# A change to a kernel

A Trainium2 kernel in raw Bass. Each change is traced through the code before it is run; then its result is given, and at the end why.

## The inputs

From the reference program:

~~~python
D_MODEL = 1024
BATCH = 1
SEQ = 256
DEPTH = 2
ROPE_THETA = 10000.0
NORM_EPS = 1e-6
QBLK = 128
NEG = -1e30
A_HEADS = 6
A_HEAD_DIM = 64
A_CONFIGS = ((128, 1), (512, 4), (2048, 16))
B_HEADS = 6
B_NOPE = 64
B_ROPE = 32
B_V = 64
B_Q_LORA = 384
B_KV_LORA = 128
C_HEADS = 4
C_QK = 32
C_V = 2 * C_QK
C_SUBLN_EPS = 1e-5
A_WIDTH = A_HEADS * A_HEAD_DIM
B_WIDTH = B_HEADS * B_V
C_WIDTH = C_HEADS * C_V
MIX_WIDTH = A_WIDTH + B_WIDTH + C_WIDTH
IN_SPLITS = (A_WIDTH, A_WIDTH, A_WIDTH,
             B_Q_LORA, B_KV_LORA, B_ROPE,
             C_HEADS * 2 * C_QK, C_HEADS * 2 * C_QK, C_WIDTH)
IN_COLS = int(sum(IN_SPLITS))
D_FF = 4 * D_MODEL
DEPTH_2 = 4
N_MIXERS = 3
N_RET = len(range(0, DEPTH_2, N_MIXERS))
N_CF = len(range(1, DEPTH_2, N_MIXERS))
N_SC = len(range(2, DEPTH_2, N_MIXERS))
RET_HEADS = 4
RET_DK = D_MODEL // RET_HEADS
RET_VDIM = 2 * D_MODEL
RET_DV = RET_VDIM // RET_HEADS
RET_CHUNK = 128
RET_IN = 2 * D_MODEL + 2 * RET_VDIM
ROPE_BASE = 10000.0
def setup_inputs(seed=0):
    out = dict(first_inputs(seed))
    for name, value in second_inputs(seed + 1).items():
        if name != "x":
            out[name + "_2"] = value
    return out
def setup_inputs(seed=0):
    import zlib
    import numpy as np
    out = dict(_drawn_inputs(seed))
    spreads = {}
    factors = {'mla_q_norm_g': 7.759,
     'mla_kv_norm_g': 3.167,
     'cf_b_pw1_2': 6.71,
     'cf_b_dw_2': 3.241,
     'cf_ln_b_2': 7.594,
     'cf_b_pw2_2': 4.181}
    for name, (base, spread) in spreads.items():
        noise = np.random.default_rng([zlib.crc32(name.encode()), seed]).standard_normal(out[name].shape)
        drawn = base * np.exp(spread * noise) if base else spread * noise
        out[name] = jnp.asarray(drawn.astype(out[name].dtype))
    for name, factor in factors.items():
        out[name] = (out[name] * factor).astype(out[name].dtype)
    return out
~~~

## The kernel

This version passes the check below. Parts that the changes do not touch are left out, as marked.

~~~python
from contextlib import ExitStack
import math
import concourse.bass as bass
from concourse import mybir
F32 = mybir.dt.float32
F32R = mybir.dt.float32r
I32 = mybir.dt.int32
ALU = mybir.AluOpType
ACT = mybir.ActivationFunctionType
AX = mybir.AxisListType
P = 128
D = 1024
S = 256
NT = S // P
KC = D // P
FF = 4 * D
DEPTH1, DEPTH2 = 2, 4
AH, AD = 6, 64
BH, BN, BR, BV = 6, 64, 32, 64
BQ, BKV = 384, 128
CH, CQ, CV = 4, 32, 64
IN_COLS = 3 * AH * AD + BQ + BKV + BR + 2 * CH * 2 * CQ + CH * CV
QA, KA, VA = 0, AH * AD, 2 * AH * AD
CQ0 = 3 * AH * AD
CKV0 = CQ0 + BQ
KR0 = CKV0 + BKV
QC0 = KR0 + BR
KC0 = QC0 + 2 * CH * CQ
VC0 = KC0 + 2 * CH * CQ
GROUPS = (2, 3, 4, 0, 1)
UQ, UKV, MID_TILE, LATE_TILE, OUT_TILE = 6, 7, 8, 10, 12
RH, RDK, RDV = 4, 256, 512
CFK, SCK = 31, 3
EPS, SUB_EPS, LN_EPS = 1e-6, 1e-5, 1e-5
BQD = BN + BR
RING = 4
# ... lines 37 to 43 stand in the diff
STEPS = FF // 256
ROWS = {}
_n = 0
for _name, _count in (("ln1", 2), ("ln2", 2), ("norm", 16), ("gn", 4), ("bpw1", 2), ("wdw", CFK), ("bdw", 1),
                      ("lng", 1), ("lnb", 1), ("wconv", SCK), ("qn", 2), ("kvn", 2), ("subg", 2)):
    ROWS[_name] = _n
    _n += _count
N_ROWS = _n
ROWS_AT = [N_ROWS if c == 0 else ROWS["kvn"] if c < BQ // P else ROWS["qn"] for c in range(KC)]
TWO_PI_PARTS = (6.28125, 0.00193500518798828125, 3.0199159795e-07)
PI_BELOW = 3.1415925
SECTIONS = ([("attn", 0), ("mlp1", 0), ("attn", 1), ("mlpf", 1)]
            + [(k, i) for i, m in enumerate(("ret", "cf", "sc", "ret")) for k in (m, "mlp2")])
TILES = {"attn": 16, "mlp1": 32, "mlpf": 32, "mlp2": 32, "ret": 32, "cf": 12, "sc": 16}
C_MAPS = 2 * CH
B_END = C_MAPS + BH
MAPS = B_END + AH
B_ORDER, A_ORDER = (2, 3, 4, 5, 0, 1), (0, 1, 4, 5, 2, 3)
BLOCKS = 2 + BH + AH // 2
SETS = CH + BH + AH
STAGES, TURN_C = MAPS + 4, 15
FED = {CH: 1, CH + 1: 3, CH + 2: 4, CH + 3: 5, CH + 4: 6, CH + 5: 7}
C_FED, B23_B45_FED, B01_FED, A01_FED, A45_FED, A23_FED = 2, 3, 4, 5, 6, 7
SC_UP = (0, 3, 7, 10)
SC_OUT = (6, 13, 14, 15)
def times(n, kinds):
    return {k: n for k in kinds.split()}
ALL = "attn mlp1 mlpf mlp2 ret cf sc"
MLP = "mlp1 mlpf mlp2"
POST = "mlp2 ret cf sc"
class Section:
    def __init__(self, index):
        self.kind, self.layer = SECTIONS[index]
        self.index = index
        self.tile0 = sum(TILES[k] for k, _ in SECTIONS[:index])
        self.tiles = TILES[self.kind]
    def slot(self, c):
        return (self.tile0 + c) % RING
    def fill(self, c, i=0):
        return i + (self.tile0 + c) // RING
class Stage:
    def __init__(self, sem, incs):
        self.sem = sem
        self.base = [sum(incs.get(k, 0) for k, _ in SECTIONS[:i]) for i in range(len(SECTIONS) + 1)]
    def at(self, sec, n):
        v = n + self.base[sec.index]
        return max(v, 0) if isinstance(v, int) else v
class Chain:
    def __init__(self, eng, sem):
        self.eng, self.sem, self.n = eng, sem, 0
# ... lines 94 to 100 left out
def build(nc, a, out):
    ctx = ExitStack()
    with ctx:
        def sb(name, shape, dt=F32):
            return ctx.enter_context(nc.sbuf_tensor(name, shape, dt))
        def sem(name):
            return ctx.enter_context(nc.semaphore(name))
# ... lines 108 to 117 left out
        arena = sb("arena", [P, 16384])
# ... lines 119 to 127 left out
        z_even = sb("z_even", [P, 4, 2, Z_LEN])
# ... lines 129 to 169 left out
        cz = region(2048, KC, CFK - 1 + S + 2)
# ... lines 171 to 175 left out
        z_odd = region(13824, 4, 2, Z_LEN)
# ... lines 177 to 232 left out
        lat_T = Stage(sem("lat_T"), {"attn": 2})
        lat_hi = Stage(sem("lat_hi"), {"attn": 4})
        lat_lo = Stage(sem("lat_lo"), {"attn": 4})
        lat_ss = Stage(sem("lat_ss"), {"attn": 1})
        lat_rs = Stage(sem("lat_rs"), {"attn": 1})
        uq_ready = Stage(sem("uq_ready"), {"attn": 1})
        ukv_ready = Stage(sem("ukv_ready"), {"attn": 1})
        q_half = Stage(sem("q_half"), {"attn": 2})
        kv_half = Stage(sem("kv_half"), {"attn": 2})
        rope_done = Stage(sem("rope_done"), {"ret": 2 * RH})
        late_k = Stage(sem("late_k"), {"attn": 1})
        rope_c = Stage(sem("rope_c"), {"attn": 1})
        rope_b = Stage(sem("rope_b"), {"attn": 1})
        rope_a = Stage(sem("rope_a"), {"attn": 1})
        rope_a_late = Stage(sem("rope_a_late"), {"attn": 1})
        qkT_ready = Stage(sem("qkT_ready"), {"attn": BLOCKS})
        qkT_sb = Stage(sem("qkT_sb"), {"attn": BLOCKS})
        scores_ready = Stage(sem("scores_ready"), {"attn": MAPS})
        max_ready = Stage(sem("max_ready"), {"attn": MAPS})
        probs_ready = Stage(sem("probs_ready"), {"attn": MAPS})
        norm_done = Stage(sem("norm_done"), {"attn": MAPS})
        pT_ready = Stage(sem("pT_ready"), {"attn": SETS})
        pT_sb = Stage(sem("pT_sb"), {"attn": SETS})
        sub_sq = Stage(sem("sub_sq"), {"attn": 1})
        pv_ready = Stage(sem("pv_ready"), {"attn": CH + (BH + AH) // 2})
        pv_sb = Stage(sem("pv_sb"), {"attn": CH})
        sub_ss = Stage(sem("sub_ss"), {"attn": 1})
        sub_rs = Stage(sem("sub_rs"), {"attn": 1})
        sub_done = Stage(sem("sub_done"), {"attn": 1})
        qk_low = Stage(sem("qk_low"), {"ret": 2 * RH})
        qk_sum = Stage(sem("qk_sum"), {"ret": 2 * RH})
        cs_scaled = Stage(sem("cs_scaled"), {"ret": 1})
        cs_turned = Stage(sem("cs_turned"), {"ret": 1})
        cs_sb = Stage(sem("cs_sb"), {"ret": 1})
        decay_in = Stage(sem("decay_in"), {"ret": 16})
        ret_scores = Stage(sem("ret_scores"), {"ret": RH})
        ret_decayed = Stage(sem("ret_decayed"), {"ret": RH})
        ret_pv = Stage(sem("ret_pv"), {"ret": RH})
        gn_var = Stage(sem("gn_var"), {"ret": RH, "cf": 2})
        gn_rs = Stage(sem("gn_rs"), {"ret": RH, "cf": 2})
        gn_shift = Stage(sem("gn_shift"), {"ret": RH, "cf": 2})
        y_normed = Stage(sem("y_normed"), {"ret": RH, "cf": 2})
        y_gated = Stage(sem("y_gated"), {"ret": RH})
# ... lines 276 to 283 stand in the diff
        conv_T = Stage(sem("conv_T"), {"cf": 3})
        silu_done = Stage(sem("silu_done"), {"cf": 8})
        out_first = Stage(sem("out_first"), {"cf": 3})
        bias_in = Stage(sem("bias_in"), {"cf": 16})
        hh_ready = Stage(sem("hh_ready"), {"cf": 4})
        gates_sb = Stage(sem("gates_sb"), {"sc": 8})
        z_done = Stage(sem("z_done"), {"sc": 4})
        y_ready = Stage(sem("y_ready"), {"sc": 4})
        first_g_in, first_T, first_ready = sem("first_g_in"), sem("first_T"), sem("first_ready")
        first_hi, first_lo = sem("first_hi"), sem("first_lo")
        x_in, ident_in, rope_in, masks_in = [sem(f"x_in{t}") for t in range(NT)], sem("ident_in"), sem("rope_in"), sem("masks_in")
        rows_in, pos_in, lam_in, inv_in = sem("rows_in"), sem("pos_in"), sem("lam_in"), sem("inv_in")
        rowsT, gains_ready = sem("rowsT"), sem("gains_ready")
        angle_ready, sin_ready, lam_sum, lam_exp = sem("angle_ready"), sem("sin_ready"), sem("lam_sum"), sem("lam_exp")
        halves_ready = sem("halves_ready")
        vec_step, pool_step, act_step = sem("vec_step"), sem("pool_step"), sem("act_step")
        stored = sem("stored")
        sections = [Section(i) for i in range(len(SECTIONS))]
        pairs = [(sections[i - 1] if i else None, sec) for i, sec in enumerate(sections)]
        def gain(name, index, c):
            r = ROWS[name] + index
            return gcol[:, c, r:r + 1]
        def xT_bank(sec, c, t):
            if sec.index == 0 and t == 1:
                return ps[:, 2 + c // 4, c % 4 * P:(c % 4 + 1) * P]
            return ps[:, 4 + c // 2, c % 2 * S + t * P:c % 2 * S + (t + 1) * P]
        def up_bank(k):
            return 6 - 2 * (k % 2)
        def norm_gain(sec, c):
            return first_g[:, c:c + 1] if sec.index == 0 else gain(*norm_of(sec), c)
        def before_cf(sec):
            return sec.index + 1 < len(sections) and sections[sec.index + 1].kind == "cf"
        def half_step(v, k):
            return v[:, k % 2, :, k // 2 * P:(k // 2 + 1) * P]
        def z_pair(j):
            return z_odd if j % 2 else z_even
        def conv_at(c, h=0):
            return c + 1 - (c > VEC_CHUNK) + 3 * h
        def two(v):
            return v.rearrange("p (a b) -> p a b", a=2)
        def map_at(s):
            return s if 0 <= s < MAPS else None
        def block_of(m):
# ... lines 327 to 420 left out
                for g in (4, 5, 6, 7):
                    for h in range(2):
                        yield w[h, :, :, 512 * g:512 * g + 512]
                for n in range(2 * RH):
                    c = n % 2 * D + n // 2 * RDK
                    yield w_qk[:, :, c:c + RDK]
                for g in (8, 9, 10, 11):
                    for h in range(2):
                        yield w[h, :, :, 512 * g:512 * g + 512]
                yield from down_tiles(a["ret_w_out_2"][l // 3], 2 * D)
            elif sec.kind == "cf":
                w = a["cf_w_pw1_2"][0].rearrange("(c p) n -> p c n", p=P)
                for n in range(8):
                    c = (n % 2) * D + (n // 2) * 256
                    yield w[:, :, c:c + 256]
                yield from down_tiles(a["cf_w_pw2_2"][0], D)
            elif sec.kind == "sc":
                w = a["sc_w_in_2"][0].rearrange("(c p) n -> p c n", p=P)
                outs = list(down_tiles(a["sc_w_out_2"][0], D))
                for n in range(16):
                    if n in SC_OUT:
                        yield outs[SC_OUT.index(n)]
                    else:
                        j = max(i for i in range(4) if SC_UP[i] <= n)
                        c = (n - SC_UP[j]) * D + j * 256
                        yield w[:, :, c:c + 256]
        def down_tiles(w, k):
            for s in range(k // 256):
                yield w[256 * s:256 * s + 256, :].rearrange("(c p) n -> p c n", p=P)
        block = ctx.enter_context(nc.Block())
        @block.sync
        def _(sp):
            def load(sec, c, view):
                slot = sec.slot(c)
                sp.wait_ge(lo_ready[slot], sec.fill(c))
                n = view.shape[1] * view.shape[2]
                dst = w_raw[:, slot, 0:n].rearrange("p (c n) -> p c n", c=view.shape[1])
                sp.dma_start(dst, view).then_inc(raw_in[slot], 16)
            def load_constants():
                for dst, src, s in (*row_loads,
                                    (pos_i[:], a["positions_2"][0].rearrange("(t p) -> p t", p=P), pos_in),
                                    (s_inv, a["c_invfreq"].to_broadcast([P, 128]), inv_in),
                                    (lam_rows[:].rearrange("p l n -> p (l n)"), a["diff_lambda"].rearrange("(o l) a b -> o (l a b)", o=1).to_broadcast([P, DEPTH1 * 4 * CQ]), lam_in),
# ... lines 464 to 476 stand in the diff
                    c = slice(h * 512, (h + 1) * 512)
                    sp.wait_ge(x_half.sem, x_half.at(last, 2 * t + h + 1))
                    sp.dma_start(out[0, t * P:(t + 1) * P, c], x[:, t, c]).then_inc(stored, 16)
            sp.wait_ge(stored, 32 * NT)
        @block.tensor
        def _(pe):
            def tile_ready(sec, c):
                slot = sec.slot(c)
                pe.wait_ge(lo_ready[slot], sec.fill(c) + 1)
                return slot
            def three(dst, lh, ll, rh, rl, start, stop):
                pe.matmul(dst, lh, rh, start=start, stop=False)
                pe.matmul(dst, lh, rl, start=False, stop=False)
                return pe.matmul(dst, ll, rh, start=False, stop=stop)
            def keep_busy(bank, n):
                for _ in range(n):
                    pe.matmul(ps[:, bank, 0:S], ident[:], masks[:, 0, 0:S], start=True, stop=True)
            def feed_x(prev, sec, t):
                if t == 1 and sec.index > 0:
                    pe.wait_ge(xT_lo.sem, xT_lo.at(sec, KC))
                for h in range(2):
                    if prev is not None:
                        pe.wait_ge(x_half.sem, x_half.at(prev, 2 * t + h + 1))
                    for c in range(4 * h, 4 * h + 4):
                        ins = pe.transpose(xT_bank(sec, c, t), x[:, t, c * P:(c + 1) * P], ident[:])
                        if c % 2:
                            ins.then_inc(xT_ready.sem, 1)
            def slow_feed(prev, sec):
                return prev is not None and prev.kind == "mlpf"
            def wide_part(sec, c, t, kc, n, wsl, bank, off, start, stop):
                slot = sec.slot(c)
                pe.wait_ge(xT_lo.sem, xT_lo.at(sec, 8 * t + kc + 1))
                return three(ps[:, bank, off:off + n], xT_h[:, kc, t * P:(t + 1) * P], xT_l[:, kc, t * P:(t + 1) * P],
                             w_hi[:, slot, wsl], w_lo[:, slot, wsl], start, stop)
            def very_first_group(sec):
                for h in range(2):
                    for t in range(NT):
                        for kl in range(4):
                            if h == 0 and kl == 0:
                                pe.wait_ge(first_lo, 1)
                            elif h == 1 or kl == 2:
                                tile_ready(sec, h)
                            ins = wide_part(sec, h, t, 4 * h + kl, 512, slice(kl * 512, (kl + 1) * 512), t, 0,
# ... lines 520 to 938 left out
                pe.wait_ge(qk_sum.sem, qk_sum.at(sec, 2 * RH))
                pv(0)
                pv(1)
                group(10)
                pv(2)
                pv(3)
                def turn_y(k, bank):
                    pe.wait_ge(y_gated.sem, y_gated.at(sec, k // 2 + 1))
                    for c in range(2):
                        for t in range(NT):
                            ins = pe.transpose(ps[:, bank, c * S + t * P:c * S + (t + 1) * P],
                                               ry[:, t, (2 * k + c) * P:(2 * k + c + 1) * P], ident[:])
                    ins.then_inc(feed_T.sem, 1)
                pe.wait_ge(evac_a.sem, evac_a.at(sec, 7))
                turn_y(0, 0)
                turn_y(1, 1)
                group(11)
                pe.wait_ge(y_normed.sem, y_normed.at(sec, RH))
                turn_y(2, 4)
                pe.wait_ge(feed_lo.sem, feed_lo.at(sec, 2))
                slot = tile_ready(sec, 24)
                for t in range(NT):
                    if t == 1:
                        pe.wait_ge(evac_a.sem, evac_a.at(sec, 8))
                    for cc in range(2):
                        for h in range(2):
                            ins = down_part(slot, 0, cc, t, h, cc == 0, False)
                ins.then_inc(used[slot], 1)
                for k in range(3, 8):
                    if k > 3:
                        pe.wait_ge(feed_lo.sem, feed_lo.at(sec, k - 1))
                    turn_y(k, 4 + k % 2)
                    down(sec, k - 2, 22 + k)
                last_downs(sec, 6, 30, then)
            def cf(prev, sec, then):
                first_ups(prev, sec)
                turn_ups(sec, 0, cwide, lambda: pe.wait_ge(wu_sb.sem, wu_sb.at(sec, 1)))
                turn_scales(sec)
                def conv(c, tok=slice(0, S)):
                    bank = c % 4
                    if c == 0:
                        pe.wait_ge(taps_ready, 1)
                    if tok.start > 0:
# ... lines 982 to 989 stand in the diff
                                            z_pair(c // 2)[:, g, c % 2, 4 * r + tok.start:4 * r + tok.stop], start=r == 0, stop=r == TAP_SETS - 1)
                    ins.then_inc(conv_e.sem, 1)
                def back(c, t):
                    return pe.transpose(ps[:, 4 + 2 * t + c // 4, (c % 4) * P:(c % 4 + 1) * P], ccv[:, c, t * P:(t + 1) * P], ident[:])
                def back_late(t):
                    for c in range(4, KC):
                        ins = back(c, t)
                    ins.then_inc(conv_T.sem, 1)
                up(sec, 6, 2, lambda: turn_ups(sec, 1, cwide, lambda: pe.wait_ge(wu_sb.sem, wu_sb.at(sec, 2))))
                up(sec, 7, 3)
                conv(0)
                conv(1)
                pe.wait_ge(glu_done.sem, glu_done.at(sec, 1))
                up(sec, 4, 4)
                up(sec, 5, 5)
                pe.wait_ge(glu_done.sem, glu_done.at(sec, 2))
                up(sec, 6, 6)
                up(sec, 7, 7)
                conv(2)
                conv(4)
                conv(5, slice(0, P))
                pe.wait_ge(glu_done.sem, glu_done.at(sec, 4))
                conv(6, slice(0, P))
                conv(7, slice(0, P))
                pe.wait_ge(conv_a.sem, conv_a.at(sec, conv_at(2)))
                pe.wait_ge(conv_v.sem, conv_v.at(sec, 1))
                for t in range(NT):
                    for c in range(4):
                        ins = back(c, t)
                    if t == 0:
                        ins.then_inc(conv_T.sem, 1)
                pe.wait_ge(conv_a.sem, conv_a.at(sec, conv_at(7)))
                back_late(0)
                conv(5, slice(P, S))
                conv(6, slice(P, S))
                def turn_half(t, k):
                    for f in range(2):
                        ins = pe.transpose(ps[:, 4 + 2 * t + k % 2, k // 2 * S + f * P:k // 2 * S + (f + 1) * P],
                                           ch[:, t, (2 * k + f) * P:(2 * k + f + 1) * P], ident[:])
                    ins.then_inc(feed_T.sem, 1)
                def out_half(t, k):
                    slot = tile_ready(sec, 8 + k)
                    pe.wait_ge(feed_lo.sem, feed_lo.at(sec, 4 * t + k + 1))
# ... lines 1033 to 1050 left out
                pe.wait_ge(conv_a.sem, conv_a.at(sec, conv_at(5, 1)))
                out_half(0, 0)
                pe.wait_ge(conv_a.sem, conv_a.at(sec, conv_at(7, 1)))
# ... lines 1054 to 1101 left out
        def _(act):
            def prepare(sec, c):
                if sec.tile0 + c + AHEAD >= N_TILES:
                    return
                slot, fill = sec.slot(c + AHEAD), sec.fill(c + AHEAD)
                act.wait_ge(raw_in[slot], fill * 16 + 16)
                act.wait_ge(used[slot], fill)
                act.activation(w_hi[:, slot, :], w_raw[:, slot, :], ACT.Copy).then_inc(hi_ready[slot], 1)
            def prepare_first():
                act.wait_ge(raw_in[0], 16)
                act.activation(w_hi[:, 0, 0:TW // 2], w_raw[:, 0, 0:TW // 2], ACT.Copy).then_inc(first_hi, 1)
                act.activation(w_hi[:, 0, TW // 2:TW], w_raw[:, 0, TW // 2:TW], ACT.Copy).then_inc(hi_ready[0], 1)
            def prepare_half(sec, c, i):
# ... lines 1115 to 1117 left out
                if i == 0:
                    act.wait_ge(raw_in[slot], fill * 16 + 16)
                    act.wait_ge(used[slot], fill)
                    act.activation(w_hi[:, slot, part], w_raw[:, slot, part], ACT.Copy)
                else:
                    act.activation(w_hi[:, slot, part], w_raw[:, slot, part], ACT.Copy).then_inc(hi_ready[slot], 1)
# ... lines 1124 to 1152 left out
            def feed_x(sec, t):
                for c in range(KC):
                    if c % 2 == 0:
                        act.wait_ge(xT_ready.sem, xT_ready.at(sec, 4 * t + (2 * (c // 4) + 2 if sec.index == 0 and t == 1 else c // 2 + 1)))
                    act.activation(xT_h[:, c, t * P:(t + 1) * P], xT_bank(sec, c, t), ACT.Copy,
                                   scale=norm_gain(sec, c)).then_inc(xT_hi.sem, 1)
            def begin(prev, sec):
                for t in range(NT):
                    if prev is not None and not (prev.kind == "cf" and t == 0):
                        sum_added(prev, t)
                    if sec is None:
                        continue
# ... lines 1165 to 1188 left out
            def mlp(prev, sec):
# ... lines 1190 to 1197 left out
                for k in range(2):
                    act.wait_ge(uT_ready.sem, uT_ready.at(sec, k + 1))
                    act.activation(u_h[:, k, :, :].rearrange("p a b -> p (a b)"), ps[:, 4 + k, :], ACT.Copy).then_inc(feed_hi.sem, 1)
# ... lines 1201 to 1203 left out
                for k in range(2, STEPS):
                    act.wait_ge(used[sec.slot(2 * k - 2)], sec.fill(2 * k - 2) + 1)
                    act.wait_ge(sum_done.sem, sum_done.at(sec, k - 3))
                    act.activation(two(ulow[:, k % 2, :]), ps[:, up_bank(k):up_bank(k) + 2, S:2 * S], ACT.Copy).then_inc(low_sb.sem, 1)
# ... lines 1208 to 1212 left out
                    act.activation(u_h[:, k % 2, :, :].rearrange("p a b -> p (a b)"), sq[:, k % 2, :], ACT.Copy).then_inc(feed_hi.sem, 1)
                    prepare(sec, 2 * k)
            def evac(sec, g, n=512):
# ... lines 1216 to 1218 left out
                if sec.kind == "attn":
                    c = 512 * GROUPS[g]
                    ins = act.activation(pr[:, 0, c:c + n], ps[:, b, 0:n], ACT.Copy, scale=rstd[:, 0:1])
                elif g < 8:
                    ins = act.activation(rv[:, 0, 512 * g:512 * g + 512], ps[:, b, :], ACT.Copy, scale=rstd[:, 0:1])
# ... lines 1224 to 1234 left out
            def attn(prev, sec):
# ... lines 1236 to 1253 left out
                for c in range(4):
                    act.wait_ge(lat_T.sem, lat_T.at(sec, c // 2 + 1))
                    act.activation(u_h[:, c // 2, c % 2, :], ps[:, 4 + c // 2, (c % 2) * S:(c % 2 + 1) * S], ACT.Copy,
# ... lines 1257 to 1261 left out
                for t in range(NT):
# ... lines 1263 to 1266 left out
                    for h in range(2):
                        n = BH * BQD // 2
                        ins = act.activation(qb[:, t, :, :].rearrange("p h d -> p (h d)")[:, h * n:(h + 1) * n],
                                             ps[:, (2, 0)[t] + h, 0:n], ACT.Copy, scale=lrs[:, t:t + 1])
                    ins.then_inc(q_half.sem, 1)
                def block_out(m):
# ... lines 1273 to 1277 left out
                    act.activation(qkT[0:d, b % 2, :], ps[0:d, 4, :], ACT.Copy).then_inc(qkT_sb.sem, 1)
                for s in range(STAGES):
                    if block_at(s) is not None:
                        block_out(block_at(s))
                    if s == TURN_C:
                        act.wait_ge(feed_T.sem, feed_T.at(sec, 1))
                        act.activation(u_h[:, 0, :, :].rearrange("p a b -> p (a b)"), ps[:, 4, :], ACT.Copy,
                                       scale=gain("subg", sec.layer, 0)).then_inc(feed_hi.sem, 1)
                    m = map_at(s - 3)
                    if ends_set(m):
# ... lines 1288 to 1291 left out
                        act.activation(pT[:, e % 3, :], ps[:, 6, 0:384], ACT.Copy).then_inc(pT_sb.sem, 1)
# ... lines 1293 to 1302 left out
                    if m is not None and m >= C_MAPS and m % 2:
# ... lines 1304 to 1307 left out
                        act.activation(pair_out(i)[0], ps[:, 7, 0:S], ACT.Copy).then_inc(feed_hi.sem, 1)
# ... lines 1309 to 1313 left out
                    if s == 11:
                        act.wait_ge(late_k.sem, late_k.at(sec, 1))
                        act.activation(pr[:, 0, 512:VA], ps[:, 0, 0:256], ACT.Copy, scale=rstd[:, 0:1]).then_inc(evac_a.sem, 1)
                    if s == 15:
                        act.wait_ge(used[sec.slot(LATE_TILE + 1)], sec.fill(LATE_TILE + 1) + 1)
                        act.activation(pr[:, 0, VA:1024], ps[:, 2, 0:256], ACT.Copy, scale=rstd[:, 0:1]).then_inc(evac_a.sem, 1)
# ... lines 1320 to 1326 left out
            def ret(prev, sec):
# ... lines 1328 to 1338 left out
                for g in range(1, 4):
                    evac(sec, g - 1)
                    prepare(sec, 2 * g)
                    if g == 2:
                        act.wait_ge(cs_turned.sem, cs_turned.at(sec, 1))
                        act.activation(csT.rearrange("p a b -> p (a b)"), ps[:, 4, :], ACT.Copy).then_inc(cs_sb.sem, 1)
# ... lines 1345 to 1347 left out
                for n in range(2 * RH):
                    act.wait_ge(used[sec.slot(8 + n)], sec.fill(8 + n) + 1)
                    act.wait_ge(qk_sum.sem, qk_sum.at(sec, n - 1))
                    act.activation(qk_lows[:, n % 2, :, :], ps[:, up_bank(n):up_bank(n) + 2, S:2 * S], ACT.Copy).then_inc(qk_low.sem, 1)
# ... lines 1352 to 1356 left out
                prepare(sec, 19)
                prepare(sec, 20)
                evac(sec, 9, 512)
                norm(0)
                norm(1)
                prepare(sec, 21)
                evac(sec, 10, 512)
                prepare(sec, 22)
                def high(k):
                    act.wait_ge(feed_T.sem, feed_T.at(sec, k + 1))
                    if k >= 2:
                        act.wait_ge(used[sec.slot(24 + k - 2)], sec.fill(24 + k - 2) + 1)
                    for c in range(2):
                        g = 2 * (sec.layer // 3) + (2 * k + c) // 8
                        ins = act.activation(u_h[:, k % 2, c, :], ps[:, k if k < 2 else 4 + k % 2, c * S:(c + 1) * S], ACT.Copy,
                                             scale=gain("gn", g, (2 * k + c) % 8))
                    ins.then_inc(feed_hi.sem, 1)
                high(0)
                high(1)
                norm(2)
                norm(3)
                prepare(sec, 23)
                prepare(sec, 24)
                evac(sec, 11, 512)
                for k in range(2, 8):
                    high(k)
                    prepare(sec, 23 + k)
            def cf(prev, sec):
                def conv_out(c, h=0, tok=slice(0, S)):
                    act.wait_ge(conv_e.sem, conv_e.at(sec, conv_at(c, h)))
                    act.activation(ccv[:, c, tok], ps[:, c % 4, tok], ACT.Identity, bias=gain("bdw", 0, c)).then_inc(conv_a.sem, 1)
                begin(prev, sec)
                for t in range(NT):
                    if t == 0:
                        act.wait_ge(wu_ready.sem, wu_ready.at(sec, 1))
                    else:
                        act.wait_ge(used[sec.slot(1)], sec.fill(1) + 1)
                    act.wait_ge(rstd_ready.sem, rstd_ready.at(sec, t + 1))
                    act.activation(cwide[:, t, :], ps[:, t, :], ACT.Copy, scale=rstd[:, t:t + 1]).then_inc(wu_sb.sem, 1)
                    if t == 0:
                        prepare(sec, 0)
                act.wait_ge(scale_rows.sem, scale_rows.at(sec, 1))
                act.activation(cf_scale, ps[:, 3, 0:S], ACT.Copy).then_inc(scale_sb.sem, 1)
# ... lines 1400 to 1406 stand in the diff
                        act.wait_ge(gate_scaled.sem, gate_scaled.at(sec, j))
                    act.wait_ge(glu_done.sem, glu_done.at(sec, j - 1))
                    for f in range(2):
                        c = 2 * j + f
                        src = csg[:, j % 2, f, :] if j else ps[:, 5, f * S:(f + 1) * S]
                        ins = act.activation(csg[:, j % 2, f, :], src, ACT.Sigmoid,
                                             bias=gain("bpw1", 1, c))
                    ins.then_inc(sig_ready.sem, 1)
                    if j == 3:
                        act.activation(st[:, 8:9], mhalf[:, 0:1], ACT.Silu)
# ... lines 1417 to 1434 stand in the diff
                                   bias=gshift[:, t:t + 1]).then_inc(y_normed.sem, 1)
                def high(t, k):
                    n = 4 * t + k
                    act.wait_ge(feed_T.sem, feed_T.at(sec, n + 3 if k < 2 else n + 1))
                    if t == 1:
                        act.wait_ge(feed_lo.sem, feed_lo.at(sec, k + 1))
                    for f in range(2):
                        c = 2 * k + f
                        ins = act.activation(half_step(csl, k)[:, f, :], ps[:, 4 + 2 * t + k % 2, k // 2 * S + f * P:k // 2 * S + (f + 1) * P],
                                             ACT.Silu, scale=gain("lng", 0, c), bias=gain("lnb", 0, c))
                    ins.then_inc(silu_done.sem, 1)
                    act.wait_ge(silu_done.sem, silu_done.at(sec, n + 1))
                    if t == 1 and k < 3:
                        act.wait_ge(out_first.sem, out_first.at(sec, k + 1))
                    elif t == 1:
                        act.wait_ge(acc_ready.sem, acc_ready.at(sec, 2))
                    act.activation(half_step(u_h, k), half_step(csl, k), ACT.Copy).then_inc(feed_hi.sem, 1)
                conv_out(5, 1, slice(P, S))
                norm(0)
                conv_out(6, 1, slice(P, S))
                high(0, 0)
                high(0, 1)
                conv_out(7, 1, slice(P, S))
                act.dma_start(cbias, a["cf_b_pw2_2"].to_broadcast([P, D])).then_inc(bias_in.sem, 16)
                high(0, 2)
                high(0, 3)
                norm(1)
                for k in range(3):
                    high(1, k)
                sum_added(sec, 0)
                high(1, 3)
                prepare(sec, 9)
                prepare(sec, 10)
            def sc(prev, sec):
                def high(k):
                    act.wait_ge(y_ready.sem, y_ready.at(sec, k + 1))
                    if k >= 2:
                        act.wait_ge(used[sec.slot(SC_OUT[k - 2])], sec.fill(SC_OUT[k - 2]) + 1)
                    act.activation(u_h[:, k % 2, :, :], sy[:, k % 2, :, :], ACT.Copy).then_inc(feed_hi.sem, 1)
                begin(prev, sec)
                for t in range(NT):
                    if t == 0:
                        act.wait_ge(wu_ready.sem, wu_ready.at(sec, 1))
# ... lines 1478 to 1480 left out
                    act.activation(swide[:, t, :], ps[:, t, :], ACT.Copy, scale=rstd[:, t:t + 1]).then_inc(wu_sb.sem, 1)
# ... lines 1482 to 1485 left out
                act.activation(sc_scale, ps[:, 3, 0:S], ACT.Copy).then_inc(scale_sb.sem, 1)
                for n in range(15):
                    if n > 0 and n != SC_OUT[1]:
                        prepare(sec, n)
                    if n in SC_OUT:
                        continue
                    j = max(i for i in range(4) if SC_UP[i] <= n)
                    q = n - SC_UP[j]
                    if q < 2:
# ... lines 1495 to 1501 left out
                        act.activation(dst[:, j % 2, :, :].rearrange("p a b -> p (a b)"), ps[:, 4 + (3 * j + q) % 4, :],
                                       ACT.Copy).then_inc(gates_sb.sem, 1)
# ... lines 1504 to 1511 left out
            act.activation(st[:, 9:10], mhalf[:, 0:1], ACT.Copy)
# ... lines 1513 to 1591 left out
        def _(vec):
            step = Chain(vec, vec_step)
            tt, ts, stt = vec.tensor_tensor, vec.tensor_scalar, vec.scalar_tensor_tensor
            def prepare(sec, c):
                if sec.tile0 + c + AHEAD < N_TILES:
                    slot = sec.slot(c + AHEAD)
                    vec.wait_ge(hi_ready[slot], sec.fill(c + AHEAD) + 1)
                    tt(w_lo[:, slot, :], w_raw[:, slot, :], w_hi[:, slot, :].bitcast(F32), ALU.subtract).then_inc(lo_ready[slot], 1)
# ... lines 1600 to 1665 left out
            def begin(prev, sec):
                for t in range(NT):
                    if prev is not None and not (prev.kind == "cf" and t == 0):
                        add(prev, t)
                    if sec is None:
                        continue
# ... lines 1672 to 1987 left out
                gate(0)
                gate(1)
                prepare(sec, 21)
                prepare(sec, 22)
                def low(k):
                    vec.wait_ge(feed_hi.sem, feed_hi.at(sec, k + 1))
                    for c in range(2):
                        g = 2 * (sec.layer // 3) + (2 * k + c) // 8
                        ins = stt(u_l[:, k % 2, c, :], ps[:, k if k < 2 else 4 + k % 2, c * S:(c + 1) * S], gain("gn", g, (2 * k + c) % 8),
                                  u_h[:, k % 2, c, :].bitcast(F32), ALU.mult, ALU.subtract)
                    ins.then_inc(feed_lo.sem, 1)
                statistics(2)
                statistics(3)
                low(0)
                low(1)
                shift(2)
                shift(3)
                gate(2)
                prepare(sec, 23)
                prepare(sec, 24)
                gate(3)
                for k in range(2, 8):
                    low(k)
                    prepare(sec, 23 + k)
            def cf(prev, sec):
                vec.wait_ge(feed_lo.sem, feed_lo.at(prev, STEPS))
                vec.memset(cz[:, :, 0:CFK - 1], 0.0)
                vec.memset(cz[:, :, CFK - 1 + S:], 0.0)
                begin(prev, sec)
                prepare(sec, 0)
                def glu(j):
                    both = cf_scale.unsqueeze(1).to_broadcast([P, 2, S])
                    linear = cz[:, 2 * j:2 * j + 2, CFK - 1:CFK - 1 + S]
                    if j == 0:
                        vec.wait_ge(uT_ready.sem, uT_ready.at(sec, 2))
                    else:
                        vec.wait_ge(scale_sb.sem, scale_sb.at(sec, 1))
                        vec.wait_ge(used[sec.slot(2 * j + 1)], sec.fill(2 * j + 1) + 1)
                        tt(csg[:, j % 2, :, :], ps[:, 4 + (2 * j + 1) % 4, :].rearrange("p (c n) -> p c n", c=2), both, ALU.mult).then_inc(gate_scaled.sem, 1)
                        step.link(tt(linear, ps[:, 4 + 2 * j % 4, :].rearrange("p (c n) -> p c n", c=2), both, ALU.mult))
                    vec.wait_ge(sig_ready.sem, sig_ready.at(sec, j + 1))
                    for f in range(2):
                        c = 2 * j + f
# ... lines 2031 to 2042 stand in the diff
                    for k in range(first, last):
                        src, w = cz[:, c, k:k + S], gain("wdw", k, c)
                        if k == 0:
                            ins = ts(ccv[:, c, :], src, w, gain("bdw", 0, c), ALU.mult, ALU.add)
                        else:
                            ins = stt(ccv[:, c, :], src, w, ccv[:, c, :], ALU.mult, ALU.add)
                        if k == CFK - 1:
                            ins.then_inc(conv_v.sem, 1)
                        else:
                            step.link(ins)
                prepare(sec, 1)
                glu(0)
# ... lines 2055 to 2067 stand in the diff
                    vec.wait_ge(conv_T.sem, conv_T.at(sec, t + 2))
                    step.link(vec.bn_stats(bns[:, 2 * t + 1, :], ps[:, 5 + 2 * t, :]))
                    vec.bn_aggr(mv[:, t, :], bns[:, 2 * t:2 * t + 2, :].rearrange("p a b -> p (a b)")).then_inc(gn_var.sem, 1)
                def shift(t):
                    vec.wait_ge(gn_rs.sem, gn_rs.at(sec, t + 1))
                    stt(gshift[:, t:t + 1], mv[:, t:t + 1, 0], -1.0, grs[:, t:t + 1], ALU.mult, ALU.mult).then_inc(gn_shift.sem, 1)
                def low(t, k):
                    vec.wait_ge(feed_hi.sem, feed_hi.at(sec, 4 * t + k + 1))
                    tt(half_step(u_l, k), half_step(csl, k), half_step(u_h, k).bitcast(F32), ALU.subtract).then_inc(feed_lo.sem, 1)
                statistics(0)
                shift(0)
                prepare(sec, 6)
                prepare(sec, 7)
                low(0, 0)
                low(0, 1)
                low(0, 2)
                low(0, 3)
                statistics(1)
                shift(1)
                prepare(sec, 8)
                for k in range(3):
                    low(1, k)
                vec.wait_ge(bias_in.sem, bias_in.at(sec, 16))
                add(sec, 0)
                low(1, 3)
                prepare(sec, 9)
                prepare(sec, 10)
            def sc(prev, sec):
                def low(k):
                    vec.wait_ge(feed_hi.sem, feed_hi.at(sec, k + 1))
                    tt(u_l[:, k % 2, :, :], sy[:, k % 2, :, :], u_h[:, k % 2, :, :].bitcast(F32), ALU.subtract).then_inc(feed_lo.sem, 1)
                vec.wait_ge(feed_lo.sem, feed_lo.at(prev, STEPS))
                vec.memset(sz[:, :, :, 0:SCK - 1], 0.0)
                begin(prev, sec)
                prepare(sec, 0)
                prepare(sec, 1)
                for j in range(4):
                    h = SC_UP[j] + 2
                    if j > 0:
                        for c in range(SC_UP[j], h):
                            prepare(sec, c)
                    both = [P, 2, S]
                    vec.wait_ge(scale_sb.sem, scale_sb.at(sec, 1))
                    vec.wait_ge(gates_sb.sem, gates_sb.at(sec, 2 * j + 2))
# ... lines 2112 to 2186 left out
~~~

## The check

Each version is built for the chip and then run in the instruction-level simulator with its race detector on. The run must end, and the outputs must be finite and agree with the reference within bounds. A version can fail by a data race, a semaphore race, a deadlock, NaN or inf, wrong values, a read of memory that it has not written, or a refusal by the build. The simulator fills memory that was never written with NaN and refuses most reads of bytes that still belong to an earlier tile.

## Change 1, to the kernel above

~~~diff
--- before.py
+++ after.py
@@ -37,7 +37,7 @@
 Z_LEN, TAP_SETS = 284, 8
 Z_COPIES = ((0, 0), (1, 0), (2, 1), (3, 1), (0, 2), (1, 3), (3, 2), (2, 3),
             (2, 0), (3, 0), (0, 1), (1, 1), (1, 2), (0, 3), (2, 2), (3, 3))
-Z_ACT = (8, 12, 12, 6)
+Z_ACT = {0: 8, 3: 6}
 AHEAD = 3
 VEC_CHUNK = 3
 TW = 2048
@@ -276,8 +276,9 @@
         sig_ready = Stage(sem("sig_ready"), {"cf": 4})
         glu_done = Stage(sem("glu_done"), {"cf": 4})
         taps_sorted, taps_in, taps_ready = sem("taps_sorted"), sem("taps_in"), sem("taps_ready")
-        z_act = Stage(sem("z_act"), {"cf": 4})
-        z_vec = Stage(sem("z_vec"), {"cf": 4})
+        z_act = Stage(sem("z_act"), {"cf": 2})
+        z_vec = Stage(sem("z_vec"), {"cf": 2})
+        z_in = sem("z_in")
         conv_e = Stage(sem("conv_e"), {"cf": KC + 2})
         conv_a = Stage(sem("conv_a"), {"cf": KC + 2})
         conv_v = Stage(sem("conv_v"), {"cf": 1})
@@ -464,13 +465,24 @@
                                     (rope[:], a["c_rope"], rope_in), (masks[:], a["c_masks"], masks_in)):
                     with nc.allow_non_contiguous_dma(reason="256 positions"):
                         sp.dma_start(dst, src).then_inc(s, 16)
+            def strips(sec, j):
+                sp.wait_ge(glu_done.sem, glu_done.at(sec, j + 1))
+                if j == 2:
+                    sp.wait_ge(conv_e.sem, conv_e.at(sec, conv_at(1)))
+                n = 1 if 2 * j + 1 == VEC_CHUNK else 2
+                for t, g in Z_COPIES:
+                    sp.dma_start(z_pair(j)[32 * t:32 * t + 32, g, 0:n, :], cz[32 * g:32 * g + 32, 2 * j:2 * j + n, t:t + Z_LEN]).then_inc(z_in, 16)
             for sec in sections:
                 for c, view in enumerate(tiles_of(sec)):
+                    if sec.kind == "cf" and c == 11:
+                        strips(sec, 1)
                     if sec.index == 0 and c < NT:
                         sp.dma_start(x[:, c, :], a["x"][0, c * P:(c + 1) * P, :]).then_inc(x_in[c], 16)
                     load(sec, c, view)
                     if sec.index == 0 and c == AHEAD:
                         load_constants()
+                if sec.kind == "cf":
+                    strips(sec, 2)
             last = sections[-1]
             for t in range(NT):
                 for h in range(2):
@@ -982,8 +994,11 @@
                         pe.wait_ge(conv_a.sem, conv_a.at(sec, conv_at(c)))
                     elif c >= 4 and c - 4 != VEC_CHUNK:
                         pe.wait_ge(conv_a.sem, conv_a.at(sec, conv_at(c - 4)))
-                    pe.wait_ge(z_act.sem, z_act.at(sec, c // 2 + 1))
-                    pe.wait_ge(z_vec.sem, z_vec.at(sec, c // 2 + 1))
+                    if c // 2 in Z_ACT:
+                        pe.wait_ge(z_act.sem, z_act.at(sec, 1 + c // 6))
+                        pe.wait_ge(z_vec.sem, z_vec.at(sec, 1 + c // 6))
+                    else:
+                        pe.wait_ge(z_in, 16 * len(Z_COPIES) * (c // 2))
                     for r in range(TAP_SETS):
                         for g in range(4):
                             ins = pe.matmul(ps[32 * g:32 * g + 32, bank, tok], tap_w[:, g, c, r, :],
@@ -1400,7 +1415,8 @@
                 for j in range(4):
                     if j > 0:
                         prepare(sec, 2 * j)
-                    prepare(sec, 2 * j + 1)
+                    if j < 3:
+                        prepare(sec, 2 * j + 1)
                     if j == 0:
                         act.wait_ge(uT_ready.sem, uT_ready.at(sec, 2))
                     else:
@@ -1417,18 +1433,20 @@
                     if j == 1:
                         conv_out(0)
                         conv_out(1)
+                    if j not in Z_ACT:
+                        continue
                     act.wait_ge(glu_done.sem, glu_done.at(sec, j + 1))
-                    if j >= 2:
-                        act.wait_ge(conv_e.sem, conv_e.at(sec, conv_at(2 * j - 3 if 2 * j - 3 != VEC_CHUNK else 2 * j - 4)))
-                    n = 1 if 2 * j + 1 == VEC_CHUNK else 2
+                    if j == 3:
+                        act.wait_ge(conv_e.sem, conv_e.at(sec, conv_at(2)))
                     for t, g in Z_COPIES[:Z_ACT[j]]:
-                        ins = act.activation(z_pair(j)[32 * t:32 * t + 32, g, 0:n, :], cz[32 * g:32 * g + 32, 2 * j:2 * j + n, t:t + Z_LEN], ACT.Copy)
+                        ins = act.activation(z_pair(j)[32 * t:32 * t + 32, g, :, :], cz[32 * g:32 * g + 32, 2 * j:2 * j + 2, t:t + Z_LEN], ACT.Copy)
                     ins.then_inc(z_act.sem, 1)
                 conv_out(2)
                 conv_out(4)
-                prepare(sec, 8)
+                prepare(sec, 7)
                 for c in (5, 6, 7):
                     conv_out(c, 0, slice(0, P))
+                prepare(sec, 8)
                 def norm(t):
                     act.wait_ge(gn_shift.sem, gn_shift.at(sec, t + 1))
                     act.activation(two(ch[:, t, :]), ps[:, 4 + 2 * t:6 + 2 * t, :], ACT.Identity, scale=grs[:, t:t + 1],
@@ -2031,12 +2049,13 @@
                         src = linear[:, f, :] if j else ps[:, 4, f * S:(f + 1) * S]
                         ins = stt(linear[:, f, :], src, gain("bpw1", 0, c), csg[:, j % 2, f, :], ALU.add, ALU.mult)
                     ins.then_inc(glu_done.sem, 1)
+                    if j not in Z_ACT:
+                        return
                     vec.wait_ge(glu_done.sem, glu_done.at(sec, j + 1))
-                    if j >= 2:
-                        vec.wait_ge(conv_e.sem, conv_e.at(sec, conv_at(2 * j - 3 if 2 * j - 3 != VEC_CHUNK else 2 * j - 4)))
-                    n = 1 if 2 * j + 1 == VEC_CHUNK else 2
+                    if j == 3:
+                        vec.wait_ge(conv_e.sem, conv_e.at(sec, conv_at(2)))
                     for t, g in Z_COPIES[Z_ACT[j]:]:
-                        ins = vec.tensor_copy(z_pair(j)[32 * t:32 * t + 32, g, 0:n, :], cz[32 * g:32 * g + 32, 2 * j:2 * j + n, t:t + Z_LEN])
+                        ins = vec.tensor_copy(z_pair(j)[32 * t:32 * t + 32, g, :, :], cz[32 * g:32 * g + 32, 2 * j:2 * j + 2, t:t + Z_LEN])
                     ins.then_inc(z_vec.sem, 1)
                 def taps(first, last):
                     c = VEC_CHUNK
@@ -2055,13 +2074,13 @@
                 prepare(sec, 2)
                 prepare(sec, 3)
                 glu(1)
-                taps(0, 12)
+                taps(0, 15)
                 prepare(sec, 4)
                 glu(2)
-                taps(12, 22)
+                taps(15, 27)
                 prepare(sec, 5)
                 glu(3)
-                taps(22, CFK)
+                taps(27, CFK)
                 def statistics(t):
                     vec.wait_ge(conv_T.sem, conv_T.at(sec, t + 1))
                     vec.bn_stats(bns[:, 2 * t, :], ps[:, 4 + 2 * t, :])
~~~

### Trace

1. Hunks in order.
 - `Z_ACT = {0: 8, 3: 6}`: pairs 1 and 2 lose their engine copies.
 - Stages: `z_act` and `z_vec` shrink to 2 per cf; one plain semaphore `z_in` is added.
 - Sync queue: `strips(sec, j)` issues 16 DMAs from `cz` into `z_pair(j)`; j=1 comes before tile 11's load and j=2 after it.
 - PE `conv`: waits on `z_act`/`z_vec` for pairs 0 and 3, and on `z_in` for pairs 1 and 2.
 - ACT: `prepare(sec, 7)` moves behind `conv_out(4)`, and `prepare(sec, 8)` behind the three half `conv_out` calls. The copy loop is skipped for j=1,2.
 - VectorE `glu`: returns early for j=1,2, before its `glu_done` wait and copies.
 - Taps are resplit 0-15, 15-27, 27-31.

2. Stage counts. `z_act.at(sec, 1 + c // 6)` gives 1 for c=0,1 and 2 for c=6,7. Each engine increments once for j=0 and once for j=3, making 2, which equals the new `{"cf": 2}`. For c=2, `z_in` must reach 16*16*1 = 256; for c=4,5 it must reach 512. The DMAs add 16 each, so 256 per strip set. There is one cf section in SECTIONS (index 1 of ret, cf, sc, ret), so no base is needed. The totals agree.

3. Bounds and operands of the strips. `cz` has CFK - 1 + S + 2 = 288 columns; the largest slice is t=3, 3:287, which fits. For j=1, 2*1+1 = 3 = VEC_CHUNK, so n=1 and only chunk 2 is copied; j=2 copies chunks 4 and 5. Z_COPIES holds all 16 (t, g) pairs. Source and destination are SBUF with 32 partitions in dim 0, which a DMA can address. Both sides have the shape [32, n, 284].

4. Is z_even overwritten too early by strips(2)? Readers of pair 0 are conv(0) and conv(1). `sp.wait_ge(conv_e.sem, conv_e.at(sec, conv_at(1)))` waits for 2, the count conv(1) posts. That closes it. For z_odd at j=3, both engines wait for conv_at(2) = 3, posted by conv(2), the only PE reader of pair 1 since chunk 3 belongs to VectorE. Closed as well.

5. Could the sync queue deadlock? strips(1) stops before load(11), with tiles 8 to 10 already issued. It needs glu_done 2, which needs tile 3 used and sig_ready 2; neither needs tile 11. load(11) needs tile 7's low part, VectorE `prepare(sec, 4)`, after taps(0, 15). Its high part comes from ACT's prepare(4) at j=2, after conv_out(0) and conv_out(1), which need only pair 0. strips(2) needs glu_done 3, which needs tile 5 used; up(5) on PE stands before conv(2). conv(2) then waits for 256, already issued. ACT's late prepare(7) handles tile 10, loaded before strips(1), and prepare(8) handles tile 11. VectorE asks for these only after statistics(0) and statistics(1). No cycle appears.

6. What goes with the block removed from `glu`? The old body ran `vec.wait_ge(glu_done.sem, glu_done.at(sec, j + 1))` for every j, immediately after the `stt` that increments glu_done. In the new body `if j not in Z_ACT: return` stands ahead of that wait, so glu(1) and glu(2) end without it.
 Who depended on it on VectorE? The next call after `glu(1)` is `taps(0, 15)`, with c = 3. Its first instruction is `ts(ccv[:, 3, :], cz[:, 3, 0:256], ...)`. For j=1, glu's f=1 pass has c = 2*1+1 = 3, and writes `linear[:, 1, :]` = cz[:, 3, 30:286]. So the tap reads columns 30 to 255 of exactly what the preceding instruction wrote.

7. Does anything else order that pair? The printed `taps` goes from `c = VEC_CHUNK` straight into `for k in range(first, last)`; it has no wait before k=0. The last `stt` of glu is not passed to `step.link`; it only has `.then_inc(glu_done.sem, 1)`. The earlier link in glu covers the linear tt, which precedes the `stt`. Line-by-line, the sequence is stt writes cz chunk 3, then ts reads it, with no VectorE wait in between.
 The Trainium skill's Vector engine page warns that the drain does not make a same-engine read-after-write safe, and that a following copy saw the writer's last columns stale with no semaphore. The kernel itself follows that rule: each tap passes through `step.link`, and bn_stats is linked before bn_aggr. The body of Chain.link is left out, but no link call lies between these two instructions. This is an unordered write and read on every schedule.

8. The same place for j=2: glu(2) writes chunks 4 and 5, while taps(15, 27) reads chunk 3 and ccv chunk 3. There is no overlap, so the missing wait costs nothing there. glu(0) and glu(3) keep their waits.

9. Does `z_in` itself hold? strips(2) waits for glu_done 3 and conv_e 2. Neither follows from strips(1) having landed: glu(2) no longer touches strips, and conv_e 2 comes from conv(1) on pair 0. So up to 32 DMAs can be in flight on one semaphore, and increments from the second set can help meet `z_in >= 256` while a DMA of the first has not landed. The Trainium skill's DMA page says that completion is not FIFO per issuing engine and describes this very case of two transfers sharing one semaphore. This is a second fault, of the semaphore kind. Its wait belongs to conv(2), placed after up(4) to up(7), and whether both sets overlap depends on the schedule.

10. Other readers of the DMA'd data. cz padding memsets come before glu(0) on VectorE, which waits on later VectorE work, and strips wait for glu_done 2 or 3; the source is settled. Chunk writes by later glu calls touch other chunks.

11. Weighing. Space, counts, bounds and progress hold up. Two orderings do not: the tap's read of cz chunk 3 right behind glu(1)'s write, which no wait separates on any schedule, and the mixed increments on `z_in`. The tap read comes first in time, before strips(2) can even be issued, because strips(2) needs glu(2). The forecast is a data race on `cz` on VectorE, with the semaphore race on `z_in` the second candidate.

Verdict before the run: it fails with a data race (chance of passing: 5 in 100).

### Result

The version failed with a data race.

~~~text
RaceCondition: Single-core race (core 0)
READ(arena) without proper synchronization with prior op WRITE(arena) which is DVE instruction #1059, but this READ is only synchronized with DVE instructions through #1057.
Prior Instruction I-16848 : DVE TensorScalarPtr out=[dt.float32@arena_set+2942:[[16384, 128], [1, 256]]] in=[dt.float32@arena_set+2942:[[16384, 128], [1, 256]], dt.float32@gcol_set+231:[[552, 128], [1, 1]], dt.float32@arena_set+13568:[[16384, 128], [1, 256]]] op0=AluOpType.add reverse0=False op1=AluOpType.mult reverse1=False apply_transpose=False is_tensor_scalar_addr=False is_scalar_tensor_tensor=True is_tensor_tensor_scan=False negate_second_output=False  update:S[glu_done]++1
Current Instruction I-16849 : DVE TensorScalarPtr out=[dt.float32@arena_set+768:[[16384, 128], [1, 256]]] in=[dt.float32@arena_set+2912:[[16384, 128], [1, 256]], dt.float32@gcol_set+233:[[552, 128], [1, 1]], dt.float32@gcol_set+264:[[552, 128], [1, 1]]] op0=AluOpType.mult reverse0=False op1=AluOpType.add reverse1=False apply_transpose=False is_tensor_scalar_addr=False is_scalar_tensor_tensor=False is_tensor_tensor_scan=False negate_second_output=False  update:S[vec_step]++1
~~~

## Trying a fix

Steps 6 and 7 found it: WRITE #1059 is `glu(1)`'s last `stt` into `cz` chunk 3 (arena 2942), and the READ at 2912 is `taps(0, 15)`'s first `ts`. Waiting before the early return cures it; step 9's `z_in` overlap needs its own wait.

~~~diff
--- before.py
+++ after.py
@@ -470,4 +470,5 @@
                 if j == 2:
                     sp.wait_ge(conv_e.sem, conv_e.at(sec, conv_at(1)))
+                    sp.wait_ge(z_in, 16 * len(Z_COPIES))
                 n = 1 if 2 * j + 1 == VEC_CHUNK else 2
                 for t, g in Z_COPIES:
@@ -2050,7 +2051,7 @@
                         ins = stt(linear[:, f, :], src, gain("bpw1", 0, c), csg[:, j % 2, f, :], ALU.add, ALU.mult)
                     ins.then_inc(glu_done.sem, 1)
+                    vec.wait_ge(glu_done.sem, glu_done.at(sec, j + 1))
                     if j not in Z_ACT:
                         return
-                    vec.wait_ge(glu_done.sem, glu_done.at(sec, j + 1))
                     if j == 3:
                         vec.wait_ge(conv_e.sem, conv_e.at(sec, conv_at(2)))
~~~

The moved `glu_done` wait orders the tap behind both `stt` writes. The new wait puts every increment of `strips(sec, 2)` after the 256 that `conv(2)` counts. No count or space changes. The first 16 DMAs and load(11) are already issued when the sync queue stops, so neither wait closes a cycle. The remaining risk lies in left-out readers and writers of the strips' regions. Chance of passing: 86 in 100.

The patched version passed the check.

The pass confirms that the moved wait orders the tap behind `glu(1)`'s write, though it was not run on a chip. The added `z_in` wait was not tested alone, so the runs show neither its need nor its effect; these rest on the code alone. The patch cures the reported fault and keeps the DMA strips. It gives up the overlap of the two strip sets; a separate semaphore for each set would keep it. `glu(2)` also waits, which step 8 shows its taps do not need.

## Why change 1 failed

The deciding rule stands on the Trainium skill's Vector engine page: program order on VectorE does not make a read safe behind an earlier write. Before the change, `vec.wait_ge(glu_done.sem, glu_done.at(sec, j + 1))` followed the last `stt` for every j and protected these lines.

Whether a chip would be harmed is unclear. That page measured stale data when the next instruction read the tail of the write at once; here the tap's read ends at column 255 and does not reach the last 30 columns written.

The trace in hindsight. Steps 6 and 7 decided it. One detail of step 7 is false: not each tap passes through `step.link`, since the last one, at `k == CFK - 1`, increments `conv_v` instead. The finding does not rest on it. Step 7 noted that the body of Chain.link is left out; the finding needs only that no link or wait lies between the pair.

Step 9's second fault was never reported by a run, because the first message came before it. By the code it is real: for a wait for at least a count, an increment is safe if it is ordered after the wait or after the increments that the wait counts, and in change 1 those of `strips(sec, 2)` were ordered after neither. In the patched version the sync queue's wait for 256 orders them after the counted ones.

To carry over. When an early return skips a block of copies, check whether a wait that now follows the return also ordered later instructions on the same engine. When DMA sets that can be in flight together increment one semaphore, check that increments of the second set cannot help to meet a wait for the first.
